# Plain 2×2 block products for the first two short-conv weight pairs, with the Winograd operands prepared behind them and the remaining pairs run as one uniform sequence

A Trainium2 kernel in Tile, reviewed for correctness before it was run.

## The reference

~~~python
import math
import jax, jax.numpy as jnp
from jax import lax
import numpy as np
D_MODEL = 1024
BATCH = 1
SEQ = 1024
DEPTH = 2
D_BRANCH = D_MODEL
S5_GROUP = 16
S5_GROUPS = D_BRANCH // S5_GROUP
S5_STATE = 64
S5_DT_MIN = 1e-3
S5_DT_MAX = 1e-1
POOL_WINDOWS = (2, 4, 8, 16)
POOL_GROUP = D_BRANCH // len(POOL_WINDOWS)
CONV_EXPAND = 2
D_CONV = CONV_EXPAND * D_MODEL
CONV_WIDTH = 3
N_EVEN = (DEPTH + 1) // 2
N_ODD = DEPTH // 2
RMS_EPS = 1e-6
kernel_name = "hybrid_s5_pool_shortconv_trunk"
def rmsnorm(x, g):
    xf = x.astype(jnp.float32)
    return xf * lax.rsqrt(jnp.mean(xf * xf, axis=-1, keepdims=True) + RMS_EPS) * g
def _cmul(ar, ai, br, bi):
    return ar * br - ai * bi, ar * bi + ai * br
def _scan_combine(e1, e2):
    a1r, a1i, b1r, b1i = e1
    a2r, a2i, b2r, b2i = e2
    ar, ai = _cmul(a2r, a2i, a1r, a1i)
    br, bi = _cmul(a2r, a2i, b1r, b1i)
    return ar, ai, br + b2r, bi + b2i
def s5_mixer(u, a_re, a_im, log_dt, b_re, b_im, c_re, c_im, d_skip, w_glu, b_glu):
    f32 = jnp.float32
    bsz, seq, _ = u.shape
    u = u.astype(f32)
    ug = u.reshape(bsz, seq, S5_GROUPS, S5_GROUP)
    dt = jnp.exp(log_dt.astype(f32))[:, None]
    lam_re = a_re.astype(f32)
    lam_im = a_im.astype(f32)
    mag = jnp.exp(lam_re * dt)
    ang = lam_im * dt
    lb_re = mag * jnp.cos(ang)
    lb_im = mag * jnp.sin(ang)
    den = lam_re * lam_re + lam_im * lam_im
    f_re = ((lb_re - 1.0) * lam_re + lb_im * lam_im) / den
    f_im = (lb_im * lam_re - (lb_re - 1.0) * lam_im) / den
    bb_re, bb_im = _cmul(f_re[..., None], f_im[..., None],
                         b_re.astype(f32), b_im.astype(f32))
    bu_re = jnp.einsum('blgh,gph->blgp', ug, bb_re)
    bu_im = jnp.einsum('blgh,gph->blgp', ug, bb_im)
    a_r = jnp.broadcast_to(lb_re, (1, seq) + lb_re.shape)
    a_i = jnp.broadcast_to(lb_im, (1, seq) + lb_im.shape)
    _, _, s_re, s_im = lax.associative_scan(
        _scan_combine, (a_r, a_i, bu_re, bu_im), axis=1)
    y = (jnp.einsum('blgp,ghp->blgh', s_re, c_re.astype(f32))
         - jnp.einsum('blgp,ghp->blgh', s_im, c_im.astype(f32)))
    y = y.reshape(bsz, seq, D_BRANCH) + d_skip * u
    y = jax.nn.gelu(y)
    z = y @ w_glu + b_glu
    val, gate = jnp.split(z, 2, axis=-1)
    return val * jax.nn.sigmoid(gate)
def pool_mixer(u, w_pool, scale):
    bsz, seq, _ = u.shape
    uf = u.astype(jnp.float32)
    cs = jnp.cumsum(uf, axis=1)
    pos = jnp.arange(seq)
    pooled = []
    for gi, w in enumerate(POOL_WINDOWS):
        c = cs[..., gi * POOL_GROUP:(gi + 1) * POOL_GROUP]
        shifted = jnp.pad(c, ((0, 0), (w, 0), (0, 0)))[:, :seq]
        count = jnp.minimum(pos + 1, w).astype(jnp.float32)[:, None]
        pooled.append((c - shifted) / count)
    diff = jnp.concatenate(pooled, axis=-1) - uf
    diff = diff.reshape(bsz, seq, len(POOL_WINDOWS), POOL_GROUP)
    out = jnp.einsum('blgc,gcd->blgd', diff, w_pool).reshape(bsz, seq, D_BRANCH)
    return out * scale
def short_conv_mixer(h, w_in, conv_w, conv_b, w_out):
    z = h @ w_in
    x_in, b_gate, c_gate, g = jnp.split(z, 4, axis=-1)
    v = c_gate * x_in
    conv = lax.conv_general_dilated(
        v, conv_w.astype(v.dtype)[:, None, :], window_strides=(1,),
        padding=[(CONV_WIDTH - 1, 0)], dimension_numbers=('NWC', 'WIO', 'NWC'),
        feature_group_count=D_CONV) + conv_b
    y = b_gate * conv * jax.nn.silu(g)
    return y @ w_out
def setup_inputs(seed: int = 0) -> dict:
    key = jax.random.key(seed)
    ks = jax.random.split(key, 24)
    f32 = jnp.float32
    nrm = lambda k, shape, s: jax.random.normal(k, shape, f32) * s
    x = jax.random.normal(ks[0], (BATCH, SEQ, D_MODEL), f32)
    norm_g = 1.0 + nrm(ks[1], (DEPTH, D_MODEL), 0.02)
    final_g = 1.0 + nrm(ks[2], (D_MODEL,), 0.02)
    ev_w_in = nrm(ks[3], (N_EVEN, D_MODEL, 4 * D_BRANCH), D_MODEL ** -0.5)
    ev_w_out = nrm(ks[4], (N_EVEN, 2 * D_BRANCH, D_MODEL), (2 * D_BRANCH) ** -0.5)
    n_idx = jnp.arange(S5_STATE, dtype=f32)
    s5_a_re = -0.5 + nrm(ks[5], (N_EVEN, S5_GROUPS, S5_STATE), 0.01)
    s5_a_im = math.pi * n_idx + nrm(ks[6], (N_EVEN, S5_GROUPS, S5_STATE), 0.01)
    s5_log_dt = jax.random.uniform(ks[7], (N_EVEN, S5_GROUPS), f32,
                                   math.log(S5_DT_MIN), math.log(S5_DT_MAX))
    bs = (2.0 * S5_GROUP) ** -0.5
    cscale = (2.0 * S5_STATE) ** -0.5
    s5_b_re = nrm(ks[8], (N_EVEN, S5_GROUPS, S5_STATE, S5_GROUP), bs)
    s5_b_im = nrm(ks[9], (N_EVEN, S5_GROUPS, S5_STATE, S5_GROUP), bs)
    s5_c_re = nrm(ks[10], (N_EVEN, S5_GROUPS, S5_GROUP, S5_STATE), cscale)
    s5_c_im = nrm(ks[11], (N_EVEN, S5_GROUPS, S5_GROUP, S5_STATE), cscale)
    s5_d = nrm(ks[12], (N_EVEN, D_BRANCH), 1.0)
    s5_w_glu = nrm(ks[13], (N_EVEN, D_BRANCH, 2 * D_BRANCH), D_BRANCH ** -0.5)
    s5_b_glu = nrm(ks[14], (N_EVEN, 2 * D_BRANCH), 0.01)
    pool_w = nrm(ks[15], (N_EVEN, len(POOL_WINDOWS), POOL_GROUP, POOL_GROUP), POOL_GROUP ** -0.5)
    pool_scale = 1.0 + nrm(ks[16], (N_EVEN, D_BRANCH), 0.02)
    sc_w_in = nrm(ks[17], (N_ODD, D_MODEL, 4 * D_CONV), D_MODEL ** -0.5)
    sc_conv_w = nrm(ks[18], (N_ODD, CONV_WIDTH, D_CONV), CONV_WIDTH ** -0.5)
    sc_conv_b = nrm(ks[19], (N_ODD, D_CONV), 0.01)
    sc_w_out = nrm(ks[20], (N_ODD, D_CONV, D_MODEL), D_CONV ** -0.5)
    return {"x": x, "norm_g": norm_g, "final_g": final_g,
            "ev_w_in": ev_w_in, "ev_w_out": ev_w_out,
            "s5_a_re": s5_a_re, "s5_a_im": s5_a_im, "s5_log_dt": s5_log_dt,
            "s5_b_re": s5_b_re, "s5_b_im": s5_b_im, "s5_c_re": s5_c_re, "s5_c_im": s5_c_im,
            "s5_d": s5_d, "s5_w_glu": s5_w_glu, "s5_b_glu": s5_b_glu,
            "pool_w": pool_w, "pool_scale": pool_scale,
            "sc_w_in": sc_w_in, "sc_conv_w": sc_conv_w, "sc_conv_b": sc_conv_b,
            "sc_w_out": sc_w_out}
def reference(x, norm_g, final_g, ev_w_in, ev_w_out, s5_a_re, s5_a_im, s5_log_dt,
              s5_b_re, s5_b_im, s5_c_re, s5_c_im, s5_d, s5_w_glu, s5_b_glu,
              pool_w, pool_scale, sc_w_in, sc_conv_w, sc_conv_b, sc_w_out):
    out_dtype = x.dtype
    h_res = x.astype(jnp.float32)
    for layer in range(DEPTH):
        h = rmsnorm(h_res, norm_g[layer])
        if layer % 2 == 0:
            i = layer // 2
            z = h @ ev_w_in[i]
            u_a, g_a, u_b, g_b = jnp.split(z, 4, axis=-1)
            y_a = s5_mixer(u_a, s5_a_re[i], s5_a_im[i], s5_log_dt[i], s5_b_re[i], s5_b_im[i],
                           s5_c_re[i], s5_c_im[i], s5_d[i], s5_w_glu[i], s5_b_glu[i])
            y_b = pool_mixer(u_b, pool_w[i], pool_scale[i])
            y = jnp.concatenate([y_a * jax.nn.silu(g_a), y_b * jax.nn.silu(g_b)], axis=-1)
            h_res = h_res + y @ ev_w_out[i]
        else:
            i = layer // 2
            h_res = h_res + short_conv_mixer(h, sc_w_in[i], sc_conv_w[i], sc_conv_b[i], sc_w_out[i])
    return rmsnorm(h_res, final_g).astype(out_dtype)
_drawn_inputs = setup_inputs
def setup_inputs(seed=0):
    import zlib
    import numpy as np
    out = dict(_drawn_inputs(seed))
    spreads = {}
    factors = {'final_g': 21.608,
     's5_a_re': 64.0,
     's5_a_im': 41.392,
     's5_log_dt': 41.808,
     's5_b_re': 58.168,
     's5_b_im': 57.584,
     's5_c_re': 58.336,
     's5_c_im': 58.912,
     's5_b_glu': 157.475,
     'pool_scale': 53.423,
     'sc_conv_b': 25.352,
     's5_d': 2.812}
    for name, (base, spread) in spreads.items():
        noise = np.random.default_rng([zlib.crc32(name.encode()), seed]).standard_normal(out[name].shape)
        drawn = base * np.exp(spread * noise) if base else spread * noise
        out[name] = __import__('jax').numpy.asarray(drawn.astype(out[name].dtype))
    for name, factor in factors.items():
        out[name] = (out[name] * factor).astype(out[name].dtype)
    return out
~~~

## The kernel before

This version passed the check below.

Parts that the change does not touch are left out, as marked.

~~~python
import math
from contextlib import ExitStack
import concourse.bass as bass
import concourse.tile as tile
from concourse import mybir
from concourse._compat import with_exitstack
F32 = mybir.dt.float32
F32R = mybir.dt.float32r
I32 = mybir.dt.int32
AF = mybir.ActivationFunctionType
ALU = mybir.AluOpType
P = 128
T = 1024
D = 1024
NK = D // P
NG = 64
NH = 16
NJ = 8
NC = 128
EPS = 1e-6
MAGIC = 12582912.0
@with_exitstack
def trunk(ctx: ExitStack, tc: tile.TileContext, a: dict, out: bass.AP):
    nc = tc.nc
    ctx.enter_context(tc.manual_schedule())
    cp = ctx.enter_context(tc.tile_pool(name="cp", bufs=1))
    ap_ = ctx.enter_context(tc.tile_pool(name="actp", bufs=1))
    wp = ctx.enter_context(tc.tile_pool(name="wp", bufs=2))
    sp = ctx.enter_context(tc.tile_pool(name="sp", bufs=1))
    dp = ctx.enter_context(tc.tile_pool(name="dp", bufs=1, space=bass.MemoryType.DRAM))
    ps_acc = ctx.enter_context(tc.tile_pool(name="ps_acc", bufs=3, space=bass.MemoryType.PSUM))
    ps_aux = ctx.enter_context(tc.tile_pool(name="ps_aux", bufs=2, space=bass.MemoryType.PSUM))
    V, A, G, PE, S = nc.vector, nc.scalar, nc.gpsimd, nc.tensor, nc.sync
    LD = nc.scalar
    ctr = [0]
    def slot(tag, shape, dtype=F32):
        ctr[0] += 1
        return sp.tile(shape, dtype, tag=tag, name=f"{tag}_{ctr[0]}")
    def blk(t):
        return t.rearrange("p (j c) -> p j c", j=NJ)
    vec = cp.tile([P, 112], F32, name="vec")
# ... lines 42 to 45 left out
    def acc_tile():
        ctr[0] += 1
        return ps_acc.tile([P, T], F32, tag="acc", name=f"acc_{ctr[0]}")
    def aux_tile():
        ctr[0] += 1
        return ps_aux.tile([P, 512], F32, tag="aux", name=f"aux_{ctr[0]}")
    act = {}
    def act_slot(k, shape):
        ctr[0] += 1
        return ap_.tile(shape, F32R, tag=f"a{k}", name=f"a{k}_{ctr[0]}")
    def act_tiles(k, shape=(T,)):
        t = act_slot(k, [P, 2, *shape])
        act[k] = (t[:, 0], t[:, 1])
        return act[k]
    def split_to(h, l, src, scale=None, e=None):
        if scale is None:
            A.activation(h, src, AF.Copy)
# ... lines 63 to 67 left out
    class Unit:
        def __init__(self, src, mm, evac=None, cols=T, fetch=None):
            self.src, self.mm, self.evac, self.cols, self.fetch = src, mm, evac, cols, fetch
    def load(u):
        ctr[0] += 1
        u.raw = wp.tile([P, T], F32, tag="raw", name=f"raw_{ctr[0]}")
        LD.dma_start(u.raw[:, : u.cols], u.src)
    def wsplit(u):
        ctr[0] += 1
        u.hi = wp.tile([P, T], F32R, tag="whi", name=f"whi_{ctr[0]}")
        u.lo = wp.tile([P, T], F32R, tag="wlo", name=f"wlo_{ctr[0]}")
        c = u.cols
        split_to(u.hi[:, :c], u.lo[:, :c], u.raw[:, :c])
    def mm_k(u, acc, k, first, last, parts, wk=None):
        h, l = parts
        wk = k if wk is None else wk
        w1 = u.hi[:, wk * P : wk * P + P]
        w2 = u.lo[:, wk * P : wk * P + P]
        for i, (w, x) in enumerate(((w1, h), (w1, l), (w2, h))):
            for n in range(2):
                PE.matmul(acc[:, n * 512 : n * 512 + 512], lhsT=w, rhs=x[:, n * 512 : n * 512 + 512],
                          start=first and i == 0, stop=last and i == 2)
    def spread(work, n):
        done = 0
        for i in range(n):
            upto = (i + 1) * len(work) // n
            yield work[done:upto]
            done = upto
    def mm_full(u, work):
        u.acc = acc_tile()
        places = spread(work, NK - 1)
# ... lines 99 to 134 left out
    ud = [dp.tile([P, NJ, NC], F32, name=f"ud{k}") for k in range(NK)]
    yd = [dp.tile([P, NJ, NC], F32, name=f"yd{k}") for k in range(NK)]
    sgad = [dp.tile([P, T], F32, name=f"sgad{k}") for k in range(NK)]
    ybd = [dp.tile([P, T], F32, name=f"ybd{k}") for k in range(NK)]
    hpd = [dp.tile([P, T], F32, name=f"hpd{k}") for k in range(NK)]
    y2d = dp.tile([16, P, T], F32, name="y2d")
    hrd = [dp.tile([P, T], F32, name=f"hrd{k}") for k in range(NK)]
    kd = dp.tile([NG, NH, 15, NH], F32, name="kd")
    md = dp.tile([P, NG, P], F32, name="md")
    con = cp.tile([P, 80], F32, name="con")
    ident = cp.tile([P, P], F32, name="ident")
    ones = cp.tile([P, P], F32, name="ones")
# ... lines 147 to 149 left out
    sgn = cp.tile([P, 1], F32, name="sgn")
    half_pi = cp.tile([P, 1], F32, name="half_pi")
# ... lines 152 to 154 left out
    rsm = cp.tile([P, 3, 8], F32, name="rsm")
    skip = cp.tile([P, NG], F32, name="skip")
    psch = cp.tile([P, 8], F32, name="psch")
    bgh = cp.tile([P, 8], F32, name="bgh")
    LR = slot("LR", [P, 2, NG, 8])
    lreW = cp.tile([P, 32], F32, name="lreW")
    limW = cp.tile([P, 2, 32], F32, name="limW")
    lre2 = cp.tile([P, 32], F32, name="lre2")
    lim2 = cp.tile([P, 2, 32], F32, name="lim2")
    fri = cp.tile([P, 2, NG], F32, name="fri")
# ... lines 165 to 177 left out
    def tt(e, o, x, y, op):
        e.tensor_tensor(out=o, in0=x, in1=y, op=op)
    def ts(e, o, x, s1, op0, s2=None, op1=None):
        if s2 is None:
            e.tensor_scalar(out=o, in0=x, scalar1=s1, scalar2=None, op0=op0)
# ... lines 183 to 186 left out
    EXPC = [1.0 / math.factorial(n) for n in range(2, 8)]
# ... lines 188 to 209 left out
    TWO_PI = 2.0 * math.pi
# ... lines 211 to 220 left out
    def s5_tables():
# ... lines 222 to 245 left out
        L = lambda ri, r0, r1: LR[:, ri, :, r0:r1]
# ... lines 247 to 298 left out
    IW = P + NH
# ... lines 300 to 303 left out
    def z_build(k):
        gs = slice(8 * k, 8 * k + 8)
        Z = slot(f"t{2 + k % 2}", [P, 8, NH, NJ])
# ... lines 307 to 331 left out
    def x_work(k):
        def piece(q):
            W, U = s5["W"], s5["U"][k]
# ... lines 335 to 365 left out
    def s5_scan():
        W = s5["W"]
# ... lines 368 to 417 left out
    def evac_ua(m):
# ... lines 419 to 422 left out
        return f
    def silu2(g, acc, th=None):
        th = acc if th is None else th
        tt(V, g, acc, rs["t"], ALU.mult)
        A.activation(th, g, AF.Tanh, scale=0.5)
        V.scalar_tensor_tensor(out=g, in0=th, scalar=1.0, in1=g, op0=ALU.add, op1=ALU.mult)
    def evac_ga(m):
        def f(u):
            g = slot(f"t{m % 2}", [P, T])
            silu2(g, u.acc)
            if m == 6:
                rs["sga"] = g
            else:
                S.dma_start(sgad[m], g)
        return f
    def shift_add(o, x, s):
        tt(V, o[:, s * P :], x[:, s * P :], x[:, : T - s * P], ALU.add) if s < 8 else None
        ob, xb = blk(o), blk(x)
        tt(V, ob[:, 0:s, 1:], xb[:, 0:s, 1:], xb[:, 8 - s : 8, 0 : P - 1], ALU.add)
        V.tensor_copy(ob[:, 0:s, 0:1], xb[:, 0:s, 0:1])
    pl = {}
    def evac_ub(m):
        gi, kk = m // 2, m % 2
        def f(u):
            w = 2 << gi
            x = slot(f"t{kk}", [P, T])
            tt(V, x, u.acc, rs["t"], ALU.mult)
            cur = x
            for lv in range(gi + 1):
# ... lines 452 to 454 left out
            p = slot("t4", [P, T])
            V.scalar_tensor_tensor(out=p, in0=cur, scalar=1.0 / w, in1=x, op0=ALU.mult, op1=ALU.subtract)
            iv = invc[:, 16 * gi : 16 * gi + 16].rearrange("p (j c) -> p j c", c=2)
            pb, xb, cbk = blk(p), blk(x), blk(cur)
            tt(V, pb[:, :, 0:2], cbk[:, :, 0:2], iv, ALU.mult)
            tt(V, pb[:, :, 0:2], pb[:, :, 0:2], xb[:, :, 0:2], ALU.subtract)
            if kk == 0:
                pl["h"] = slot("td0", [P, 2, T], F32R)
                pl["l"] = slot("td1", [P, 2, T], F32R)
            split_to(pl["h"][:, kk], pl["l"][:, kk], p)
        return f
    def evac_gb(m):
# ... lines 467 to 470 left out
        return f
    def mm_pool(u, work):
        u.accs = []
        for d in range(2):
            acc = acc_tile()
            for k in range(2):
                mm_k(u, acc, k, k == 0, k == 1, (pl["h"][:, k], pl["l"][:, k]), wk=2 * d + k)
# ... lines 478 to 487 left out
    D_ = {}
    def fetch(name, m, tags, src):
        def f():
            t = D_[name, m] = slot(tags[m % len(tags)], [P, T])
            LD.dma_start(t, src(m))
        return f
    def evac_fb(m):
        def f(u):
            x = D_["x", m]
            tt(V, x, u.acc, x, ALU.add)
            S.dma_start(hpd[m], x)
        return f
    HB = ("LR", "C1", "B1", "B2", "C2", "t8", "K", "t7")
    H0, H1 = slice(0, 512), slice(512, T)
    PARTS = {1: ("A11", "B11"), 6: ("S2", "T2"), 7: ("S3", "T3"), 5: ("S1", "T1"),
             2: ("A12", "B21"), 4: ("A22", "T4"), 3: ("S4", "B22")}
    ORDER = (1, 6, 7, 5, 2, 4, 3)
    op_ = {}
    def op_tiles(name):
        if name in ("B11", "T2"):
            if name == "B11":
                op_["big"] = slot("big", [P, 4, 4, 512], F32R)
            i = 0 if name == "B11" else 2
            op_[name] = (op_["big"][:, i], op_["big"][:, i + 1])
        elif name == "B21":
            op_[name] = tuple(slot(f"td{i}", [P, 4, 512], F32R) for i in range(2))
        else:
            i = 2 * ("T3", "T1", "T4", "B22").index(name)
            op_[name] = (act_slot(i, [P, 4, 512]), act_slot(i + 1, [P, 4, 512]))
    def op_split(name, k, src, scale=None, e=None):
        if k == 0:
            op_tiles(name)
        h, l = op_[name]
        split_to(h[:, k], l[:, k], src, scale, e)
    wring, bring = [0], [0, [None] * 3, None]
    class Pair:
        def __init__(self, i, src, name, out, late, fetch=None):
            self.i, self.src, self.name, self.out, self.late, self.fetch = i, src, name, out, late, fetch
            self.bank, self.w, self.done = {}, {}, set()
        def load(self):
            self.raw = []
            for j in range(2):
                ctr[0] += 1
                t = slot(f"t{j}", [P, T]) if self.i % 2 else wp.tile([P, T], F32, tag="raw", name=f"raw_{ctr[0]}")
                LD.dma_start(t, self.src[j])
                self.raw.append(t)
            r0, r1 = self.raw
            self.a = {"A11": r0[:, H0], "A12": r0[:, H1], "A21": r1[:, H0], "A22": r1[:, H1]}
        def sums(self, i):
            if i not in (6, 7, 3):
                return
            a = self.a
            if i == 6:
                st = slot(f"t{2 + self.i % 2}", [P, 2, 512])
                a["S1"], a["S2"] = st[:, 0], st[:, 1]
                tt(G, a["S1"], a["A21"], a["A22"], ALU.add)
                tt(G, a["S2"], a["S1"], a["A11"], ALU.subtract)
            elif i == 7:
                a["S3"] = a["A11"]
                tt(G, a["S3"], a["A11"], a["A21"], ALU.subtract)
            else:
                a["S4"] = a["S2"]
                tt(G, a["S4"], a["A12"], a["S2"], ALU.subtract)
        def split(self, i):
            ctr[0] += 1
            t = wp.tile([P, 2, 512], F32R, tag=("whi", "wlo")[wring[0] % 2], name=f"ws_{ctr[0]}")
            wring[0] += 1
            self.w[i] = t
            split_to(t[:, 0], t[:, 1], self.a[PARTS[i][0]])
        def mm(self, i):
            r = bring[0] % 6
            if r < 3:
                bring[1][r] = acc_tile()
            j, half = bring[2][bring[0]] if bring[0] < 6 else (r % 3, r // 3)
            bank = self.bank[i] = bring[1][j][:, (H0, H1)[half]]
            bring[0] += 1
            h, l = op_[PARTS[i][1]]
            w = self.w[i]
            for k in range(4):
                w1, w2 = w[:, 0, k * P : k * P + P], w[:, 1, k * P : k * P + P]
                for j, (wt, x) in enumerate(((w1, h), (w1, l), (w2, h))):
                    PE.matmul(bank, lhsT=wt, rhs=x[:, k], start=k == 0 and j == 0, stop=k == 3 and j == 2)
        def post(self, i):
            bk = self.bank[i]
            if i == 1:
                self.o = [self.out(0), None]
                A.activation(self.o[0][:, H0], bk, AF.Copy)
            elif i == 6:
                tt(V, self.o[0][:, H1], self.o[0][:, H0], bk, ALU.add)
                if 2 in self.done:
                    self.first()
            elif i == 2:
                if 6 in self.done:
                    self.first()
            elif i == 7:
                self.o[1] = self.out(1)
                tt(V, self.o[1][:, H0], self.o[0][:, H1], bk, ALU.add)
            elif i == 5:
                tt(V, self.o[1][:, H1], self.o[1][:, H0], bk, ALU.add)
                tt(V, self.o[0][:, H1], self.o[0][:, H1], bk, ALU.add)
            elif i == 4:
                tt(V, self.o[1][:, H0], self.o[1][:, H0], bk, ALU.add)
                if self.fetch:
                    self.fetch()
            else:
                tt(V, self.o[0][:, H1], self.o[0][:, H1], bk, ALU.add)
            self.done.add(i)
            return self.late(self.o) if i == 3 else []
        def first(self):
            tt(V, self.o[0][:, H0], self.o[0][:, H0], self.bank[2], ALU.add)
    START = {"glu": (1, 6, 2, 7, 5, 4, 3), "sc": (1, 2, 6, 7, 5, 4, 3)}
    BANKS = {"glu": ((0, 0), (1, 0), (2, 0), (0, 1), (1, 1), (2, 1)), "sc": ((0, 0), (1, 0), (2, 0), (2, 1), (0, 1), (1, 1))}
    def sequence(pairs, kind):
        st = [(pairs[j], i) for i in START[kind][:5] for j in range(2)]
        st += [(pairs[j], i) for j, i in ((0, 4), (0, 3), (1, 4), (1, 3))]
        return st + [(p, i) for p in pairs[2:] for i in ORDER]
    def run_pairs(pairs, kind, work, pework, tail):
        seq = sequence(pairs, kind)
        bring[2] = BANKS[kind]
        n = len(seq)
        later = []
        bring[0] = 0
        loads = {seq.index((p, 3)) - 1: pairs[p.i + 2] for p in pairs[:-2]}
        for t, (p, i) in enumerate(seq):
            for f in work.get(t, []):
                f()
            if t + 2 < n:
                seq[t + 2][0].split(seq[t + 2][1])
            if t + 4 < n:
                seq[t + 4][0].sums(seq[t + 4][1])
            if t:
                q, j = seq[t - 1]
                later += q.post(j)
            for f in tail.get(t - n + 7, []):
                f()
            for f in later[:2]:
                f()
            later = later[2:]
            if t in loads:
                loads[t].load()
            for f in pework.get(t, []):
                f()
            p.mm(i)
        for f in later:
            f()
        return lambda: seq[-1][0].post(seq[-1][1])
    def begin_pairs(pairs, kind):
        seq = sequence(pairs, kind)
        for p, i in seq[:2]:
            p.split(i)
        for p, i in seq[:4]:
            p.sums(i)
    def glu_pair(m):
        def out(j):
            t = slot(HB[m] if j else ("t9", "t6")[m % 2], [P, T])
            if j:
                D_["ya", m] = t
            return t
        def fetch():
            D_["sga", m] = slot(f"t{4 + m % 2}", [P, T])
            LD.dma_start(D_["sga", m], sgad[m])
        def late(o):
            s, y = D_["sga", m], o[1]
            return [
                lambda: A.activation(o[0], o[0], AF.Tanh, bias=bgh[:, m : m + 1], scale=0.5),
                lambda: V.scalar_tensor_tensor(out=s, in0=o[0], scalar=1.0, in1=s, op0=ALU.add, op1=ALU.mult),
                lambda: V.scalar_tensor_tensor(out=y, in0=y, scalar=bval[:, m : m + 1], in1=s,
                                               op0=ALU.add, op1=ALU.mult),
            ]
        return Pair(m, (glu[8 + m], glu[m]), ("glu", m), out, late, fetch)
    ss2 = {}
    def evac_fa(m):
        def f(u):
            x = D_["hp", m]
            h = D_["h", m] = slot(HB[m], [P, T])
            tt(V, h, u.acc, x, ALU.add)
            S.dma_start(hrd[m], h)
            if m == 0:
                ss2["a"] = slot("t6", [P, T])
                A.activation(ss2["a"], h, AF.Square)
            else:
# ... lines 669 to 671 left out
        return f
    def fa_half(m, hs):
        u, x = units[idx["fa", m]], D_["hp", m]
        if hs is H0:
            D_["h", m] = slot(HB[m], [P, T])
            if m == 6:
                ss2["q"] = slot("t9", [P, 2, 512])
        h, q = D_["h", m], ss2["q"][:, m % 2]
        tt(V, h[:, hs], u.acc[:, hs], x[:, hs], ALU.add)
        A.activation(q, h[:, hs], AF.Square)
        if hs is H1:
            S.dma_start(hrd[m], h)
    def ss_half(m, hs):
        tt(V, ss2["a"][:, hs], ss2["a"][:, hs], ss2["q"][:, m % 2], ALU.add)
    def mm_halves(hs):
        def f(u, work):
            places = spread(work, 15)
            us = [units[idx["fa", m]] for m in (6, 7)]
            for i, u in enumerate(us):
                if hs is H0:
                    u.acc = acc_tile()
                for k in range(NK):
                    if i or k:
                        for g in next(places):
                            g()
                    h, l = act[k]
                    w1, w2 = u.hi[:, k * P : k * P + P], u.lo[:, k * P : k * P + P]
                    for j, (w, x) in enumerate(((w1, h), (w1, l), (w2, h))):
                        PE.matmul(u.acc[:, hs], lhsT=w, rhs=x[:, hs], start=k == 0 and j == 0, stop=k == NK - 1 and j == 2)
        return f
    H_ = {}
    def x_pair(i):
        def late(v):
            H_["t"] = [None, None]
            c = H_["c"]
            def start(j):
                t = H_["t"][j] = slot(HB[2 + j], [P, T])
                n = 2 * i + j
                A.activation(t, v[j], AF.Identity, bias=cb[:, n : n + 1], scale=cw[2][:, n : n + 1])
            def tap(j, s):
                n = 2 * i + j
                t, w = H_["t"][j], cw[2 - s][:, n : n + 1]
                tb, vb = blk(t), blk(v[j])
                V.scalar_tensor_tensor(out=t[:, s * P :], in0=v[j][:, : T - s * P], scalar=w, in1=t[:, s * P :],
# ... lines 716 to 718 left out
            return [lambda: tt(G, v[1], v[1], c[1], ALU.mult), lambda: tt(V, v[0], v[0], c[0], ALU.mult),
                    lambda: start(0), lambda: tap(0, 1), lambda: tap(0, 2),
                    lambda: start(1), lambda: tap(1, 1), lambda: tap(1, 2)]
        return late
    def g_pair(i):
        def late(g):
            def one(j):
                th = slot(f"t{4 + j}", [P, T])
# ... lines 727 to 731 left out
    def b_pair(i):
        def late(b):
            def one(j):
                tt(V, b[j], b[j], H_["t"][j], ALU.mult)
# ... lines 736 to 738 left out
    SC = (("c", 32, lambda i: lambda o: [], ("t9", HB[0])), ("x", 0, x_pair, ("t6", HB[1])),
# ... lines 740 to 748 left out
    J_ = {"T": {}, "o": {}, "w": {}, "raw": {}, "h": {}, "bank": {}, "ring": 0, "acc": [None] * 3}
    JT = (1, 5, 7, 6, 4, 2, 3)
    JO = {0: (HB[0], HB[1]), 1: (HB[4], HB[5]), 2: (HB[2], HB[3]), 3: (HB[6], HB[7])}
    def y2_load(o, n0, n, hs):
        S.dma_start(o, y2d[n0 : n0 + n, :, hs].rearrange("n p t -> p n t"))
    def x_load(k, hs):
        if "x" not in J_:
            J_["x"] = slot("big", [P, 8, T])
# ... lines 757 to 792 left out
    JS = ("t9", "t6", "t4", "t5")
    def jw_load(w):
# ... lines 795 to 800 left out
        else:
            t = wp.tile([P, T], F32, tag="raw", name=f"raw_{ctr[0]}")
# ... lines 803 to 810 left out
    def jw_split(w):
# ... lines 812 to 815 left out
        else:
            ctr[0] += 1
            h = wp.tile([P, T], F32R, tag="whi", name=f"whi_{ctr[0]}")
            l = wp.tile([P, T], F32R, tag="wlo", name=f"wlo_{ctr[0]}")
# ... lines 820 to 878 left out
    def j_rms(c, last):
        def sums():
            if "rs" not in J_:
                J_["rs"] = slot("rs", [P, T])
# ... lines 883 to 922 left out
    def w_alloc():
        s5["W"] = slot("big", [P, 2, 32, NC])
        odd_work.extend(s5_step(i, True) for i in range(4))
        even_work.extend(s5_step(i, False) for i in range(4))
    def at_mid(s, work):
        mids.setdefault(s, []).extend(work)
    at(pre, 4, s5_b)
    UT = ("t7", "t8")
    at(pre, 5, lambda: (z_ic(), z_build(0), z_build(1), u_load(0, UT[0])))
    at(pre, 6, w_alloc)
    for k in range(8):
        s = 6 + k // 2
        t, x = t_work(k), x_work(k - 1) if k else [lambda: None] * 2
        b = [lambda k=k: z_build(k + 2)] if k < 6 else []
        n = [lambda k=k: u_load(k + 1, UT[(k + 1) % 2])] if k < 7 else []
        if k % 2 == 0:
            o = [lambda k=k, i=i: odd_work[k // 2 - 1][i]() for i in range(4)] if k else [lambda: None] * 4
            at_mid(s, [t[0], x[0], t[1], x[1], *n, o[0], t[2], *b])
        else:
            at_mid(s, [t[0], o[1], x[0], t[1], o[2], x[1], *n, t[2], o[3], *b])
    at_mid(9, x_work(7))
    at_mid(10, [lambda i=i: odd_work[3][i]() for i in range(4)])
    for i, m in enumerate((("gb", 6), ("gb", 7), ("ga", 2), ("ga", 3))):
        at_mid(idx[m], [lambda i=i, j=j: even_work[i][j]() for j in range(4)])
    at(post, 9, s5_skip)
    at(pre, 10, s5_kd)
# ... lines 949 to 955 left out
    for k in range(8):
        at(pre, ysteps[k] - 1, lambda k=k: y_prep(k))
        if k % 2 == 0 and k != 4:
            at(pre, ysteps[k] - 1, lambda k=k: mi_load(k // 2))
        at_mid(ysteps[k], y_work(k))
        if k != 3:
            at(pre, ysteps[k] + 1, lambda k=k: y_store(k))
# ... lines 963 to 966 left out
    def yb_split(k):
        split_to(*act[k], D_["yb", k])
    def y_load(ks):
        for k in ks:
            D_["y", k] = slot(HB[k], [P, T])
            S.dma_start(D_["y", k], yd[k].rearrange("p j c -> p (j c)"))
    def tmps():
        D_["tmp"] = [slot(f"t{4 + i}", [P, 2, 512]) for i in range(2)]
    def tmp(k):
        return D_["tmp"][k // 2][:, k % 2]
    def y_ops(k):
        y0, y1 = D_["y", k], D_["y", k + 4]
        return [
            lambda: (op_split("B11", k, y0[:, H0], 0.5), tt(G, tmp(k), y1[:, H1], y0[:, H1], ALU.subtract)),
            lambda: (op_split("B21", k, y1[:, H0], 0.5), tt(V, y0[:, H0], y0[:, H0], tmp(k), ALU.add)),
            lambda: (op_split("T2", k, y0[:, H0], 0.5), tt(G, y0[:, H1], y1[:, H1], y0[:, H0], ALU.subtract)),
            lambda: tt(G, y1[:, H0], y1[:, H0], y0[:, H0], ALU.subtract),
        ]
    def next_ya(ks):
        for k in ks:
            h, l = act_tiles(k)
            split_to(h, l, D_["ya", k], 0.25)
    g7 = idx["fb", 0] - 1
    at_mid(g7, [lambda k=k: (yb_load(k), yb_split(k - 3) if k > 2 else None) for k in range(7)])
    at(post, g7, lambda: (yb_load(7), mi_load(2), S.dma_start(sgad[6], rs["sga"]), y_store(3), [yb_split(k) for k in range(4, 8)]))
    f7 = idx["fb", 7]
    at(pre, f7 - 3, lambda: y_load((0, 4, 1, 5)))
    at(pre, f7 - 2, lambda: y_load((2, 6, 3, 7)))
    at(pre, f7 - 2, tmps)
    for k in range(4):
        at_mid(f7 - 2 + k // 2, [lambda k=k, i=i: y_ops(k)[i]() for i in range(4)])
    at(pre, f7, lambda: (glu_pairs[0].load(), glu_pairs[1].load()))
    at(post, f7, lambda: begin_pairs(glu_pairs, "glu"))
    glu_work = {0: [lambda: units[f7].evac(units[f7])]}
    for k in range(4):
        at(glu_work, k // 2, lambda k=k: op_split("T3", k, tmp(k), 0.5))
        at(glu_work, 2 + k // 2, lambda k=k: op_split("T1", k, D_["y", k][:, H1], 0.5))
        at(glu_work, 4 + k // 2, lambda k=k: op_split("T4", k, D_["y", k + 4][:, H0], 0.5))
        at(glu_work, 7 + k // 2, lambda k=k: op_split("B22", k, D_["y", k + 4][:, H1], 0.5))
    fa0 = idx["fa", 0]
    def first_of(s):
        load(units[s])
        load(units[s + 1])
    glu_tail = {1: [lambda: first_of(fa0)], 4: [lambda: next_ya((0, 1))], 5: [lambda: wsplit(units[fa0]), lambda: next_ya((2, 3))]}
    f6, f7a = idx["fa", 6], idx["fa", 7]
    def h_part(k, hs, gain=True, e=V):
        h, r = D_["h", k][:, hs], rs["t"][:, hs]
        if gain:
            V.scalar_tensor_tensor(out=h, in0=h, scalar=g2[:, k : k + 1], in1=r, op0=ALU.mult, op1=ALU.mult)
        else:
            tt(e, h, h, r, ALU.mult)
    def h_gain():
        for k in range(6):
            h = D_["h", k][:, H1]
            A.activation(h, h, AF.Copy, scale=g2[:, k : k + 1])
    def h_b11():
        for k in range(5):
            if k < 4:
                h_part(k, H0)
            if k:
                op_split("B11", k - 1, D_["h", k - 1][:, H0])
    def h_b21(k):
        op_split("B21", k, D_["h", k + 4][:, H0], e=V if k % 2 else G)
    def h_diff(k):
        x, y = D_["h", k + 4][:, H1], D_["h", k][:, H1]
        if k < 2:
            tt(G, tmp(k), x, y, ALU.subtract)
        else:
            V.scalar_tensor_tensor(out=tmp(k), in0=x, scalar=g2[:, k + 4 : k + 5], in1=y, op0=ALU.mult, op1=ALU.subtract)
    def h_t2():
        for k in range(4):
            tt(G if k % 2 else V, tmp(k), tmp(k), rs["t"][:, H1], ALU.mult)
        b = [D_["h", k][:, H0] for k in range(4)]
        for k in range(5):
            if k < 4:
                tt(V, b[k], b[k], tmp(k), ALU.add)
            if k:
                op_split("T2", k - 1, b[k - 1])
    def h_t1(k):
        h_part(k + 4, H1, k > 1, G)
        tt(G, D_["h", k][:, H1], D_["h", k + 4][:, H1], D_["h", k][:, H0], ALU.subtract)
    def h_t4(k):
        tt(G, D_["h", k + 4][:, H0], D_["h", k + 4][:, H0], D_["h", k][:, H0], ALU.subtract)
    def rs_new():
        rs["t"] = slot("rs", [P, T])
    rms2 = [rms_work(lambda hs=hs: [ss2["a"][:, hs]], lambda hs=hs: rs["t"][:, hs], 512) for hs in (H0, H1)]
    def placed(n, d):
        return [lambda i=i: [f() for f in d.get(i, [])] for i in range(n)]
    at(pre, f6, fetch("hp", 7, ("t2", "t3"), lambda m: hpd[m]))
    at_mid(f6, placed(15, {3: [lambda: (sc_pairs[0].load(), sc_pairs[1].load())], 6: [h_gain],
                           9: [lambda: fa_half(6, H0), lambda: ss_half(6, H0)]}))
    at(pre, f7a, lambda: (rs_new(), fa_half(7, H0), ss_half(7, H0)))
    at_mid(f7a, placed(15, {3: [rms2[0][0], tmps, lambda: h_diff(0), lambda: h_diff(1)],
                            7: [rms2[0][1]], 8: [lambda: fa_half(6, H1), h_b11],
                            9: [lambda: ss_half(6, H1), lambda: begin_pairs(sc_pairs, "sc")]}))
    sc_work = {0: [lambda: fa_half(7, H1), lambda: h_part(4, H0), lambda: ss_half(7, H1), lambda: h_part(5, H0)],
               1: [lambda: h_b21(0), lambda: h_part(6, H0), lambda: h_b21(1), lambda: h_part(7, H0),
                   lambda: h_diff(2), lambda: h_b21(2), lambda: h_b21(3)],
               3: [lambda: h_diff(3)],
               4: [h_t2]}
    for k in range(4):
        at(sc_work, 5, lambda k=k: op_split("T3", k, tmp(k)))
        at(sc_work, 6, lambda k=k: h_t1(k))
        at(sc_work, 7, lambda k=k: op_split("T1", k, D_["h", k][:, H1]))
        at(sc_work, 7, lambda k=k: h_t4(k))
        at(sc_work, 8, lambda k=k: op_split("T4", k, D_["h", k + 4][:, H0]))
        at(sc_work, 9, lambda k=k: op_split("B22", k, D_["h", k + 4][:, H1]))
    sc_pe = {1: [rms2[1][0]], 3: [rms2[1][1]]}
    sc_tail = {-2: [lambda: jw_load(0), lambda: jw_load(1)],
               2: [lambda: [x_load(k, H0) for k in range(4)], lambda: jw_load(4)],
               3: [lambda: jw_load(2), lambda: [x_load(k, H1) for k in range(4)]],
               4: [lambda: [jb_split(1, n) for n in range(4)], lambda: jw_load(5)],
               5: [lambda: jw_split(0), lambda: [jb_split(1, n) for n in range(4, 8)], lambda: jw_load(3),
                   lambda: jw_load(6), lambda: jw_load(7), lambda: jw_sum(4)]}
    j_pre, j_mid = {}, {}
    NS = 32
    for w in range(1, 28):
        at(j_pre, {26: 18, 27: 20}.get(w, w - 1), lambda w=w: jw_split(w))
    for x in range(6):
        i = JT[x + 1]
        for n in range(8):
            if x == 0:
                at(j_pre, n // 2, lambda i=i, n=n: jb_sum(i, n, V))
            at(j_pre, 4 * x + n // 2, lambda i=i, n=n: jb_split(i, n))
    for x in (1, 2):
        for n in range(8):
            at(j_pre, 4 * x + n // 2 - 1, lambda i=JT[x + 1], n=n: jb_sum(i, n, V))
    for k in range(4):
        at(j_pre, 1 + (k + 1) // 2, lambda k=k: y22_load(k))
# ... lines 1096 to 1125 left out
    at(j_pre, 31, lambda: norm_q(0))
    xs = slot("big", [P, NK, T])
    for i in range(3):
        ctr[0] += 1
        u = units[i]
        if i < 2:
            u.raw = wp.tile([P, T], F32, tag="raw", name=f"raw_{ctr[0]}")
            u.hi = wp.tile([P, T], F32R, tag="whi", name=f"whi_{ctr[0]}")
            u.lo = wp.tile([P, T], F32R, tag="wlo", name=f"wlo_{ctr[0]}")
        else:
            u.raw, u.hi, u.lo = slot("t0", [P, T]), slot("t1", [P, T], F32R), slot("td1", [P, T], F32R)
    def x_in(k, n0=0, n1=T):
        S.dma_start(xs[:, k, n0:n1], a["xT"][k, :, n0:n1])
    def w_in(i, c0, c1):
        S.dma_start(units[i].raw[:, c0:c1], win[i, :, c0:c1])
    def x_split(k, n0=0, n1=T):
        h, l = act_tiles(k) if n0 == 0 else act[k]
        g = g1[:, k : k + 1]
        A.activation(h[:, n0:n1], xs[:, k, n0:n1], AF.Copy, scale=g)
        V.scalar_tensor_tensor(out=l[:, n0:n1], in0=xs[:, k, n0:n1], scalar=g, in1=h[:, n0:n1],
                               op0=ALU.mult, op1=ALU.subtract)
    def w_split(i, c0, c1):
        u = units[i]
        split_to(u.hi[:, c0:c1], u.lo[:, c0:c1], u.raw[:, c0:c1])
    ssq = slot("t8", [P, T])
    def sq_x(k):
# ... lines 1152 to 1157 left out
    warm = cp.tile([P, 1], F32, name="warm")
    A.activation(warm, ones[:, 0:1], AF.Tanh)
    wps = aux_tile()
    for i in range(14):
        PE.matmul(wps[:, 0:P], lhsT=ones, rhs=ones, start=True, stop=True)
    x_in(0, 0, 512)
    w_in(0, 0, 256)
# ... lines 1165 to 1193 left out
    for i in range(3, 5):
        load(units[i])
    ts(V, psch, psc, 0.5, ALU.mult)
    ts(V, bgh, bgate, 0.5, ALU.mult)
    for i in range(3):
        units[i].acc = acc_tile()
    rs["t"] = slot("rs", [P, T])
    s5_tables()
    rw = rms_work(lambda: [ssq], lambda: rs["t"], T)
    order = [(k, i) for k in range(6) for i in range(3)] + [(k, i) for i in range(3) for k in (6, 7)]
    for k, i in order:
        if (k, i) == (6, 0):
            rw[0]()
        elif (k, i) == (6, 1):
            wsplit(units[3])
        elif (k, i) == (7, 1):
            rw[1]()
            A.activation(warm, ones[:, 0:1], AF.Tanh)
        mm_k(units[i], units[i].acc, k, k == 0, k == NK - 1, act[k])
    def steps(s0, s1, first, early=False):
        for s in range(s0, s1):
            u = units[s]
            if s == s0 and early:
                first()
            if s + 1 < s1:
                wsplit(units[s + 1])
            if s + 2 < s1:
                load(units[s + 2])
            if u.fetch:
                u.fetch()
            if s == s0:
                if not early:
                    first()
            elif units[s - 1].evac:
                units[s - 1].evac(units[s - 1])
            for f in pre.get(s, []):
                f()
            u.mm(u, mids.get(s, []))
            for f in post.get(s, []):
                f()
    N = len(units)
    steps(3, fa0, lambda: [units[i].evac(units[i]) for i in range(3)], True)
    end = run_pairs(glu_pairs, "glu", glu_work, {}, glu_tail)
    next_ya((4,))
    def first_fa():
        late = end()
        for k in range(5, 8):
            for f in late[:3] if k == 7 else []:
                f()
            next_ya((k,))
    steps(fa0, N, first_fa, True)
    end2 = run_pairs(sc_pairs, "sc", sc_work, sc_pe, sc_tail)
    late = []
    for t in range(NS):
        if t:
            j_post(t - 1)
        else:
            late = end2()
        for f in j_pre.get(t, []):
            f()
        if t in (1, 2):
            late[t - 1]()
        j_mm(t, j_mid.get(t, {}))
    j_post(NS - 1)
    for f in j_pre[NS] + rQ[1]:
        f()
    norm_q(1)
def kernel(**inputs):
    import numpy as np
    import concourse.bacc as bacc
    from concourse.bass_utils import run_bass_kernel_spmd
    x = {k: np.asarray(v) for k, v in inputs.items()}
    f32 = np.float32
# ... lines 1267 to 1271 left out
    A_, B_ = x["s5_a_re"][0], x["s5_a_im"][0]
# ... lines 1273 to 1278 left out
    ngp[:, 1] = both(B_.T)
    ngp[:, 2] = x["s5_log_dt"][0][None, :]
    ngp[:, 3] = np.repeat(x["s5_d"][0].reshape(NG, NH).T, NJ, axis=0)
    con = np.zeros((P, 80), f32)
# ... lines 1283 to 1294 left out
    arrays = {
# ... lines 1296 to 1305 left out
        "wout": np.concatenate([units_of(x["ev_w_out"][0][:D]), units_of(x["ev_w_out"][0][D:])], axis=0),
        "glu": units_of(x["s5_w_glu"][0]),
        "pw": x["pool_w"][0].reshape(4, 2, P, 2, P).transpose(0, 2, 3, 1, 4).reshape(4, P, 512),
        "scin": units_of(x["sc_w_in"][0]),
# ... lines 1310 to 1313 left out
    aps = {k: nc.dram_tensor(f"in_{k}", v.shape, mybir.dt.from_np(v.dtype), kind="ExternalInput").ap()
           for k, v in arrays.items()}
    out = nc.dram_tensor("out_t", (NK, P, T), F32, kind="ExternalOutput").ap()
# ... lines 1317 to 1322 left out
~~~

## The change

The short-conv phase used to start its Winograd pairs before all operand sums were ready, with a special start order and bank map. This version computes the first two pairs (four weight units, `c` and `x` of group 0) as ordinary block products over B11, B21, B12 and B22, which need only normalised and split data. The sums T1, T2, T3 and T4 are formed while those 16 matmul groups run. The other pairs then follow in `ORDER`, and the gated convolution of the first `x` pair is passed in as initial `later` work.

~~~diff
--- before.py
+++ after.py
@@ -508,8 +508,10 @@
             if name == "B11":
                 op_["big"] = slot("big", [P, 4, 4, 512], F32R)
             i = 0 if name == "B11" else 2
             op_[name] = (op_["big"][:, i], op_["big"][:, i + 1])
+        elif name == "B12":
+            op_[name] = (op_["big"][:, 2], op_["big"][:, 3])
         elif name == "B21":
             op_[name] = tuple(slot(f"td{i}", [P, 4, 512], F32R) for i in range(2))
         else:
             i = 2 * ("T3", "T1", "T4", "B22").index(name)
@@ -594,21 +596,23 @@
             self.done.add(i)
             return self.late(self.o) if i == 3 else []
         def first(self):
             tt(V, self.o[0][:, H0], self.o[0][:, H0], self.bank[2], ALU.add)
-    START = {"glu": (1, 6, 2, 7, 5, 4, 3), "sc": (1, 2, 6, 7, 5, 4, 3)}
-    BANKS = {"glu": ((0, 0), (1, 0), (2, 0), (0, 1), (1, 1), (2, 1)), "sc": ((0, 0), (1, 0), (2, 0), (2, 1), (0, 1), (1, 1))}
+    START = {"glu": (1, 6, 2, 7, 5, 4, 3)}
+    BANKS = {"glu": ((0, 0), (1, 0), (2, 0), (0, 1), (1, 1), (2, 1)), "sc": ((0, 0), (1, 0), (2, 0), (0, 1), (1, 1), (2, 1))}
     def sequence(pairs, kind):
+        if kind == "sc":
+            return [(p, i) for p in pairs for i in ORDER]
         st = [(pairs[j], i) for i in START[kind][:5] for j in range(2)]
         st += [(pairs[j], i) for j, i in ((0, 4), (0, 3), (1, 4), (1, 3))]
         return st + [(p, i) for p in pairs[2:] for i in ORDER]
-    def run_pairs(pairs, kind, work, pework, tail):
+    def run_pairs(pairs, kind, work, tail, later=()):
         seq = sequence(pairs, kind)
         bring[2] = BANKS[kind]
         n = len(seq)
-        later = []
+        later = list(later)
         bring[0] = 0
-        loads = {seq.index((p, 3)) - 1: pairs[p.i + 2] for p in pairs[:-2]}
+        loads = {seq.index((p, 3)) - 1: q for p, q in zip(pairs, pairs[2:])}
         for t, (p, i) in enumerate(seq):
             for f in work.get(t, []):
                 f()
             if t + 2 < n:
@@ -624,19 +628,18 @@
                 f()
             later = later[2:]
             if t in loads:
                 loads[t].load()
-            for f in pework.get(t, []):
-                f()
             p.mm(i)
         for f in later:
             f()
         return lambda: seq[-1][0].post(seq[-1][1])
     def begin_pairs(pairs, kind):
         seq = sequence(pairs, kind)
         for p, i in seq[:2]:
+            p.sums(i)
             p.split(i)
-        for p, i in seq[:4]:
+        for p, i in seq[2:4]:
             p.sums(i)
     def glu_pair(m):
         def out(j):
             t = slot(HB[m] if j else ("t9", "t6")[m % 2], [P, T])
@@ -1014,65 +1017,101 @@
         if gain:
             V.scalar_tensor_tensor(out=h, in0=h, scalar=g2[:, k : k + 1], in1=r, op0=ALU.mult, op1=ALU.mult)
         else:
             tt(e, h, h, r, ALU.mult)
-    def h_gain():
-        for k in range(6):
-            h = D_["h", k][:, H1]
-            A.activation(h, h, AF.Copy, scale=g2[:, k : k + 1])
     def h_b11():
         for k in range(5):
             if k < 4:
                 h_part(k, H0)
             if k:
                 op_split("B11", k - 1, D_["h", k - 1][:, H0])
     def h_b21(k):
-        op_split("B21", k, D_["h", k + 4][:, H0], e=V if k % 2 else G)
-    def h_diff(k):
-        x, y = D_["h", k + 4][:, H1], D_["h", k][:, H1]
-        if k < 2:
-            tt(G, tmp(k), x, y, ALU.subtract)
-        else:
-            V.scalar_tensor_tensor(out=tmp(k), in0=x, scalar=g2[:, k + 4 : k + 5], in1=y, op0=ALU.mult, op1=ALU.subtract)
-    def h_t2():
-        for k in range(4):
-            tt(G if k % 2 else V, tmp(k), tmp(k), rs["t"][:, H1], ALU.mult)
-        b = [D_["h", k][:, H0] for k in range(4)]
-        for k in range(5):
-            if k < 4:
-                tt(V, b[k], b[k], tmp(k), ALU.add)
-            if k:
-                op_split("T2", k - 1, b[k - 1])
+        h_part(k + 4, H0)
+        op_split("B21", k, D_["h", k + 4][:, H0])
+    def h_b12(k):
+        h_part(k, H1)
+        op_split("B12", k, D_["h", k][:, H1])
+    def h_b22(k):
+        h_part(k + 4, H1)
+        op_split("B22", k, D_["h", k + 4][:, H1])
+        tt(G, tmp(k), D_["h", k + 4][:, H1], D_["h", k][:, H1], ALU.subtract)
     def h_t1(k):
-        h_part(k + 4, H1, k > 1, G)
-        tt(G, D_["h", k][:, H1], D_["h", k + 4][:, H1], D_["h", k][:, H0], ALU.subtract)
+        h = D_["h", k]
+        tt(V, h[:, H1], h[:, H1], h[:, H0], ALU.subtract)
+        op_split("T1", k, h[:, H1])
+        tt(V, h[:, H0], D_["h", k + 4][:, H1], h[:, H1], ALU.subtract)
+        tt(G, D_["h", k + 4][:, H0], D_["h", k + 4][:, H0], h[:, H0], ALU.subtract)
+    def h_t2(k):
+        op_split("T2", k, D_["h", k][:, H0])
     def h_t4(k):
-        tt(G, D_["h", k + 4][:, H0], D_["h", k + 4][:, H0], D_["h", k][:, H0], ALU.subtract)
+        op_split("T4", k, D_["h", k + 4][:, H0])
     def rs_new():
         rs["t"] = slot("rs", [P, T])
     rms2 = [rms_work(lambda hs=hs: [ss2["a"][:, hs]], lambda hs=hs: rs["t"][:, hs], 512) for hs in (H0, H1)]
     def placed(n, d):
         return [lambda i=i: [f() for f in d.get(i, [])] for i in range(n)]
     at(pre, f6, fetch("hp", 7, ("t2", "t3"), lambda m: hpd[m]))
-    at_mid(f6, placed(15, {3: [lambda: (sc_pairs[0].load(), sc_pairs[1].load())], 6: [h_gain],
-                           9: [lambda: fa_half(6, H0), lambda: ss_half(6, H0)]}))
+    at_mid(f6, placed(15, {3: [lambda: (sc_pairs[0].load(), sc_pairs[1].load())], 9: [lambda: fa_half(6, H0), lambda: ss_half(6, H0)]}))
     at(pre, f7a, lambda: (rs_new(), fa_half(7, H0), ss_half(7, H0)))
-    at_mid(f7a, placed(15, {3: [rms2[0][0], tmps, lambda: h_diff(0), lambda: h_diff(1)],
+    at_mid(f7a, placed(15, {3: [rms2[0][0]],
                             7: [rms2[0][1]], 8: [lambda: fa_half(6, H1), h_b11],
-                            9: [lambda: ss_half(6, H1), lambda: begin_pairs(sc_pairs, "sc")]}))
-    sc_work = {0: [lambda: fa_half(7, H1), lambda: h_part(4, H0), lambda: ss_half(7, H1), lambda: h_part(5, H0)],
-               1: [lambda: h_b21(0), lambda: h_part(6, H0), lambda: h_b21(1), lambda: h_part(7, H0),
-                   lambda: h_diff(2), lambda: h_b21(2), lambda: h_b21(3)],
-               3: [lambda: h_diff(3)],
-               4: [h_t2]}
-    for k in range(4):
-        at(sc_work, 5, lambda k=k: op_split("T3", k, tmp(k)))
-        at(sc_work, 6, lambda k=k: h_t1(k))
-        at(sc_work, 7, lambda k=k: op_split("T1", k, D_["h", k][:, H1]))
-        at(sc_work, 7, lambda k=k: h_t4(k))
-        at(sc_work, 8, lambda k=k: op_split("T4", k, D_["h", k + 4][:, H0]))
-        at(sc_work, 9, lambda k=k: op_split("B22", k, D_["h", k + 4][:, H1]))
-    sc_pe = {1: [rms2[1][0]], 3: [rms2[1][1]]}
+                            9: [lambda: ss_half(6, H1), lambda: (first_w(0, 0), first_w(1, 0))]}))
+    fw, fo, facc = {}, {}, {}
+    def first_w(u, kh):
+        ctr[0] += 1
+        if u < 2:
+            t = fw[u, kh] = wp.tile([P, 2, 512], F32R, tag=("whi", "wlo")[u], name=f"ws_{ctr[0]}")
+        else:
+            if u == 2:
+                fw["x", kh] = act_slot(kh, [P, 2, 2, 512])
+            t = fw[u, kh] = fw["x", kh][:, u - 2]
+        split_to(t[:, 0], t[:, 1], sc_pairs[u // 2].raw[u % 2][:, (H0, H1)[kh]])
+    def first_mm(n):
+        q, u = n // 4, n % 4
+        half, kh = q // 2, q % 2
+        if kh == 0 and u % 2 == 0:
+            facc[half, u // 2] = acc_tile()
+        bank = facc[half, u // 2][:, (H0, H1)[u % 2]]
+        h, l = op_[("B11", "B21", "B12", "B22")[q]]
+        w = fw[u, kh]
+        for k in range(4):
+            w1, w2 = w[:, 0, k * P : k * P + P], w[:, 1, k * P : k * P + P]
+            for j, (wt, x) in enumerate(((w1, h), (w1, l), (w2, h))):
+                PE.matmul(bank, lhsT=wt, rhs=x[:, k], start=kh == 0 and k == 0 and j == 0, stop=kh == 1 and k == 3 and j == 2)
+    def first_out(half, u):
+        if half == 0:
+            t = fo[u] = slot(("t9", "t3", "t6", HB[1])[u], [P, T])
+            H_.setdefault("cx"[u // 2], [None, None])[u % 2] = t
+        hs = (H0, H1)[half]
+        A.activation(fo[u][:, hs], facc[half, u // 2][:, (H0, H1)[u % 2]], AF.Copy)
+    first_pre = {0: [lambda: fa_half(7, H1), lambda: first_w(2, 0), lambda: ss_half(7, H1)],
+                 1: [lambda: first_w(3, 0), lambda: h_b21(0)],
+                 2: [lambda: first_w(0, 1), lambda: h_b21(1)],
+                 3: [lambda: first_w(1, 1), lambda: h_b21(2)],
+                 4: [lambda: h_b21(3), lambda: first_w(2, 1)],
+                 5: [lambda: first_w(3, 1), lambda: first_out(0, 0), lambda: h_b12(0)],
+                 6: [lambda: first_out(0, 1), lambda: h_b12(1), lambda: h_b12(2), tmps],
+                 7: [lambda: first_out(0, 2), lambda: h_b12(3)],
+                 8: [lambda: h_b22(0), lambda: h_b22(1)],
+                 9: [lambda: h_b22(2), lambda: h_b22(3)],
+                 10: [lambda: h_t1(0)],
+                 11: [lambda: h_t1(1)],
+                 12: [lambda: first_out(0, 3), lambda: h_t1(2)],
+                 13: [lambda: first_out(1, 0), lambda: h_t1(3), lambda: h_t2(0), lambda: h_t2(1)],
+                 14: [lambda: first_out(1, 1), lambda: h_t2(2), lambda: h_t2(3), lambda: h_t4(0)],
+                 15: [lambda: first_out(1, 2), lambda: h_t4(1), lambda: h_t4(2), lambda: h_t4(3)]}
+    first_pe = {2: [rms2[1][0]], 4: [rms2[1][1]]}
+    at(first_pre, 4, lambda: sc_pairs[2].load())
+    at(first_pre, 6, lambda: sc_pairs[3].load())
+    at(first_pre, 14, lambda: begin_pairs(sc_pairs[2:], "sc"))
+    sc_work = {0: [lambda: first_out(1, 3), lambda: [op_split("T3", k, tmp(k)) for k in range(4)]]}
+    def first_pairs():
+        for n in range(16):
+            for f in first_pre.get(n, []):
+                f()
+            for f in first_pe.get(n, []):
+                f()
+            first_mm(n)
     sc_tail = {-2: [lambda: jw_load(0), lambda: jw_load(1)],
                2: [lambda: [x_load(k, H0) for k in range(4)], lambda: jw_load(4)],
                3: [lambda: jw_load(2), lambda: [x_load(k, H1) for k in range(4)]],
                4: [lambda: [jb_split(1, n) for n in range(4)], lambda: jw_load(5)],
@@ -1232,18 +1271,19 @@
             for f in post.get(s, []):
                 f()
     N = len(units)
     steps(3, fa0, lambda: [units[i].evac(units[i]) for i in range(3)], True)
-    end = run_pairs(glu_pairs, "glu", glu_work, {}, glu_tail)
+    end = run_pairs(glu_pairs, "glu", glu_work, glu_tail)
     next_ya((4,))
     def first_fa():
         late = end()
         for k in range(5, 8):
             for f in late[:3] if k == 7 else []:
                 f()
             next_ya((k,))
     steps(fa0, N, first_fa, True)
-    end2 = run_pairs(sc_pairs, "sc", sc_work, sc_pe, sc_tail)
+    first_pairs()
+    end2 = run_pairs(sc_pairs[2:], "sc", sc_work, sc_tail, sc_pairs[1].late(fo))
     late = []
     for t in range(NS):
         if t:
             j_post(t - 1)
~~~

## The check

The check is the build for the chip, then a run in the instruction-level simulator with its race detector on. The run must end, and the outputs must be finite and agree with the reference within bounds. The ways it can end:

A. it passes
B. a data race: two accesses to the same memory (SBUF, PSUM or DRAM) that nothing orders, a PSUM bank conflict among them
C. a semaphore race: a wait that different increments can meet, or an increment or clear that is not ordered with a wait and can change what the wait sees
D. deadlock or hang: instructions wait on each other for ever, whether the build finds the cycle, the simulator stops, or the run times out
E. NaN or inf turns up in an output or on the way
F. wrong values: finite, but they differ from the reference by more than the check allows
G. a read of memory that was never written or still holds another tile's data, or an access out of bounds
H. the build refuses the kernel: no space, an operand or instruction that the hardware rules do not allow, or a check of the builder such as low-precision accumulation
I. the chip stops the program with an error

## The review, before the run

**Algebra.** `first_mm` takes `q` as (token half, k half) against `("B11", "B21", "B12", "B22")[q]`, and weights `raw[u % 2][:, (H0, H1)[kh]]`. That gives C11 = A11·B11 + A12·B21 and so on, with start and stop on the right matmuls. The new sums are T1 = B12−B11, T2 = B22−T1, T3 = B22−B12 and T4 = B21−T2. They match `PARTS` and the plus sign in `post(4)`. `tmp(k)` is read from H1 at steps 8–9, before `h_t1` overwrites it at 10–13. All safe.

**PSUM.** `ps_acc` has three two-bank slots.
- `facc[0,0]` takes fa5's old slot, and `facc[0,1]` takes fa6's, emptied at f7a place 8.
- `facc[1,0]` (n=8) takes fa7's, emptied at step 0.
- `facc[1,1]` (n=10) takes `facc[0,0]`'s, read out at steps 5 and 6.
- `run_pairs` reuses the last three after the `first_out` calls at steps 12–15 and `sc_work[0]`. Safe.

**Weight tiles.** `whi`/`wlo` hold two tiles each. fa6's pair is free by place 9 and fa7's by step 2. At step 14 `fw[0,0]` and `fw[1,0]` are past their last uses, n=8 and n=9. Act slots 0 and 1 are free after fa7, and T3 takes them only after n=15. Raw tiles are reloaded after their last split: step 4 against 3, and step 6 against 5. Safe.

**B12 and T2 share `big[:, 2:4]`.** B12 is last read at n=11 and T2 is written at steps 13–14. Safe, but this is why the T2 split was separated from `h_t1` and moved later.

**One-slot tags of `first_out`.** `sp` has `bufs=1`.
- `t9` held `ss2["q"]`, last used at step 0; it is needed at step 5.
- `t3` held hp 7, last used at step 0; it is needed at step 6.
- `t6` held `ss2["a"]`, last read around step 2; it is needed at step 7.
- `HB[1]`, tag `C1`, holds `D_["h", 1]`. `fo[3]` is created and first written by `first_out(0, 3)` at step 12.

The last entry does not close. `h_t1(1)` at step 11 is not the last use of `D_["h", 1]`, because it leaves T2 in `h[:, H0]`. `h_t2(1)` at step 13 then runs `op_split("T2", k, D_["h", k][:, H0])` on it.

So the write of `fo[3]` needs the release of `D_["h", 1]`, and that release needs the T2 split of k=1. Both `first_out` and the high part of `split_to` are `A.activation`. Under `tc.manual_schedule()` ScalarE meets step 12 first. It waits for a slot that only its own later instruction can free, which is a cycle over slot `C1`.

The old order had no such cycle. It made its last accesses to `D_["h", k]` in `sc_work[7]`, before the posts that allocated `HB[0]` and `HB[1]`. The other `HB` reuse is safe: `start(j)` takes `HB[2]` and `HB[3]` in `run_pairs`, after step 14.

**Second fault, in values.** `sc_pairs[1].late(fo)` passes a dict keyed 0..3. `x_pair`'s `late(v)` uses `v[0]` and `v[1]`, which are `fo[0]` and `fo[1]`, the `c` tiles. `H_["c"]` holds the same two. `tt(G, v[1], v[1], c[1], ALU.mult)` therefore squares `c`, and `fo[2]` and `fo[3]` are never read. Unless an omitted wrapper remaps the argument, channels of group 0 come out as conv(c·c). The argument should be `H_["x"]`. This would show as wrong finite values if the build got that far.

**Remaining sequence.** `run_pairs(sc_pairs[2:])` has 30·7 = 210 steps, and 210 % 6 = 0, so the last three accumulators are drained in order for the J phase. `loads` by `zip` is correct. `begin_pairs` forms S2 before splitting it and overwrites A11 only after its split. Safe.

**Least trust:** `first_out(0, 3)` on `HB[1]` at step 12 against `h_t2(1)` at step 13. The residual doubt is whether the schedule may hoist the T2 split. If it may, the `late(fo)` mistake decides.

A 0.04, B 0.02, C 0.01, D 0.64, E 0.01, F 0.20, G 0.04, H 0.03, I 0.01

Forecast: D

## The result

The version deadlocked.

~~~text
DeadlockException: Deadlock detected!
Tile C1_683_6107 (needed by I-6108, InstActivation from kernel.py::1085) is waiting for a slot of tag 'C1' of pool 'sp' (bufs=1); all of that tag's slots are held by C1_609_5438.
If the tiles on a line above must be live at the same time, raise bufs= for their tag or give some of them another tag.
  line 1357, in kernel: with tile.TileContext(nc) as tc:
~~~

## The repair

A later version passed the same check. Against the failing version:

~~~diff
--- before.py
+++ after.py
@@ -1089,20 +1089,20 @@
                  3: [lambda: first_w(1, 1), lambda: h_b21(2)],
                  4: [lambda: h_b21(3), lambda: first_w(2, 1)],
                  5: [lambda: first_w(3, 1), lambda: first_out(0, 0), lambda: h_b12(0)],
                  6: [lambda: first_out(0, 1), lambda: h_b12(1), lambda: h_b12(2), tmps],
                  7: [lambda: first_out(0, 2), lambda: h_b12(3)],
                  8: [lambda: h_b22(0), lambda: h_b22(1)],
                  9: [lambda: h_b22(2), lambda: h_b22(3)],
                  10: [lambda: h_t1(0)],
                  11: [lambda: h_t1(1)],
-                 12: [lambda: first_out(0, 3), lambda: h_t1(2)],
-                 13: [lambda: first_out(1, 0), lambda: h_t1(3), lambda: h_t2(0), lambda: h_t2(1)],
+                 12: [lambda: h_t2(0), lambda: h_t2(1), lambda: first_out(0, 3), lambda: h_t1(2)],
+                 13: [lambda: first_out(1, 0), lambda: h_t1(3)],
                  14: [lambda: first_out(1, 1), lambda: h_t2(2), lambda: h_t2(3), lambda: h_t4(0)],
                  15: [lambda: first_out(1, 2), lambda: h_t4(1), lambda: h_t4(2), lambda: h_t4(3)]}
     first_pe = {2: [rms2[1][0]], 4: [rms2[1][1]]}
     at(first_pre, 4, lambda: sc_pairs[2].load())
     at(first_pre, 6, lambda: sc_pairs[3].load())
     at(first_pre, 14, lambda: begin_pairs(sc_pairs[2:], "sc"))
     sc_work = {0: [lambda: first_out(1, 3), lambda: [op_split("T3", k, tmp(k)) for k in range(4)]]}
     def first_pairs():
         for n in range(16):
@@ -1276,19 +1276,19 @@
     next_ya((4,))
     def first_fa():
         late = end()
         for k in range(5, 8):
             for f in late[:3] if k == 7 else []:
                 f()
             next_ya((k,))
     steps(fa0, N, first_fa, True)
     first_pairs()
-    end2 = run_pairs(sc_pairs[2:], "sc", sc_work, sc_tail, sc_pairs[1].late(fo))
+    end2 = run_pairs(sc_pairs[2:], "sc", sc_work, sc_tail, sc_pairs[1].late([fo[2], fo[3]]))
     late = []
     for t in range(NS):
         if t:
             j_post(t - 1)
         else:
             late = end2()
         for f in j_pre.get(t, []):
             f()
         if t in (1, 2):
~~~

## Which parts matter

Each of these was run through the same check:

- only the part of the repair at lines 1098 to 1099 (from `12: [lambda: first_out(0, 3), lambda: h_t1(2)],`) of the failing version: gave wrong values ("output 0 (1, 1024, 1024): relative error 2.220e-02 (under 2e-2 is asked for); farthest at (0, 0, 314): -30.90609359741211 for -18.53700065612793")
- only the part of the repair at lines 1285 to 1285 (from `end2 = run_pairs(sc_pairs[2:], "sc", sc_work, sc_tail, sc_pairs[1].lat`) of the failing version: deadlocked, as before

## Why

The fault is the order of steps 12 and 13 in `first_pre`, together with a tag that has one slot:

- `12: [lambda: first_out(0, 3), lambda: h_t1(2)],`
- `13: [lambda: first_out(1, 0), lambda: h_t1(3), lambda: h_t2(0), lambda: h_t2(1)],`

**The holder, first in code order.** `evac_fa(1)` creates `D_["h", 1]` with `slot(HB[m], [P, T])`. `HB[1]` is `C1`, and pool `sp` has `bufs=1`. At step 11, `h_t1(1)` writes T2 for k=1 into `h[:, H0]` of that tile, so the tile is still needed.

**The waiter, second.** At step 12, `first_out(0, 3)` takes `fo[3]` from `("t9", "t3", "t6", HB[1])[u]`, which is again `C1`. Its first write is `A.activation(fo[u][:, hs], ...)`. Counting back from the repair's hunk, whose first line is 1089 (the entry for step 3), this call stands at line 1085. The message names the same line: "InstActivation from kernel.py::1085".

**The release, third.** At step 13, `h_t2(1)` runs `op_split("T2", k, D_["h", k][:, H0])`, the last use of `D_["h", 1]`. With no scale given, the high part of `split_to` is `A.activation(h, src, AF.Copy)`.

The waiter and this read, which the release needs, are both ScalarE instructions, and the kernel runs under `tc.manual_schedule()`. ScalarE stops at step 12 for a slot that cannot be freed before its own instruction at step 13. The message reports this as `C1_683_6107` waiting while the only slot is held by `C1_609_5438`.

**The repair at lines 1098 to 1099** moves `h_t2(0)` and `h_t2(1)` ahead of `first_out(0, 3)`. The last reader of `D_["h", 1]` then comes before the new tile's first write. This cures the cycle rather than hiding it: no tag or buffer count changes, and the release now precedes the wait.

The move has room. T2 overwrites `big[:, 2:4]`, where B12 lies, and `first_mm(11)` is B12's last reader (q=2 covers n=8 to 11). Of the two moved calls, only `h_t2(1)` touches the `C1` tile. `h_t2(0)` has to lead it, because `op_split` creates `op_["T2"]` at `k == 0`.

Run alone, this part removed the deadlock and exposed wrong values: relative error 2.220e-02 against the 2e-2 asked for.

**The repair at line 1285** has nothing to do with the deadlock; alone, it deadlocked as before. It removes a second, independent fault. `late(fo)` passes a dict with keys 0 to 3, so `v[0]` and `v[1]` are `fo[0]` and `fo[1]`. `H_["c"]` holds those same tiles. `tt(G, v[1], v[1], c[1], ALU.mult)` and its partner therefore square `c`, and the `x` products in `fo[2]` and `fo[3]` do not enter that convolution. `late([fo[2], fo[3]])` passes the right tiles. With both parts the check passes, so both were needed.

**Not settled.** The message does not print which line made `C1_609_5438`. That it is `D_["h", 1]` follows from the code and from the part run that cured the wait, although some lines that allocate slots are left out. Giving `fo[3]` another tag was not run.

## On a chip

The build refuses the program, so the deadlock itself never reaches a chip. The cycle is not a checker's artefact: ScalarE's queue is strict FIFO by the Trainium skill (PSUM — Partial Sum Buffer), so a wait on a later instruction of the same queue would hang, and without the wait `first_out(0, 3)` would write the same `[:, H0]` columns that still hold T2 for k=1. By the code, the `late(fo)` fault is plain arithmetic and would give wrong numbers on a chip as well.

## The review in hindsight

The review was right. The deciding step was to ask, for each one-slot tag of `first_out`, what the old tile's last use was, and not to stop at the plausible one: "`h_t1(1)` at step 11 is not the last use of `D_["h", 1]`, because it leaves T2 in `h[:, H0]`." It then observed that the waiter and the high part of that later split are both `A.activation`, which turns a late release into a cycle.

It also found the second fault in `late(fo)` and ranked the two correctly: the build stops on the slot first, and wrong values follow once that is cured. The part runs show exactly this order. Its hedge about an omitted wrapper around `late` was fair with those lines left out, and the run of the first part alone, beside the passing version, closed it. Its suggested argument `H_["x"]` holds the same two tiles as the repair's `[fo[2], fo[3]]`.

## What to carry to other kernels

When a change places a new tile on a one-slot tag, list every remaining reader of the old tile, including those that read a value computed in place into it, and check that the last one stands before the new tile's first write. Under a manual schedule, a remaining reader that runs on the same engine as the new write and comes later in its order closes a cycle, as it did here. When one container replaces a pair of tiles as an argument, check which elements the callee's indices 0 and 1 now name; here a second fault stayed hidden from the check behind the deadlock until the first was cured.
